# A change to a kernel

A Trainium2 kernel in raw Bass. Each change is traced through the code before it is run; then its result is given, and at the end why.

## The inputs

From the reference program:

~~~python
D_MODEL = 1024
BATCH = 1
SEQ = 1024
DEPTH = 2
N_MIXERS = 2
N_HEADS = 8
HEAD_DIM = 64
V_DIM = 2 * HEAD_DIM
Q_BLOCK = 128
ROPE_THETA = 10000.0
CONV_WIDTH = 3
D_FF = 2816
RMS_EPS = 1e-5
N_ATTN_LAYERS = (DEPTH + N_MIXERS - 1) // N_MIXERS
N_CONV_LAYERS = (DEPTH + N_MIXERS - 2) // N_MIXERS
kernel_name = 'hybrid_diffattn_shortconv_encoder'
_drawn_inputs = setup_inputs
def setup_inputs(seed: int = 0) -> dict:
    key = jax.random.key(seed)
    ks = jax.random.split(key, 24)
    def nrm(k, shape, scale):
        return jax.random.normal(k, shape, dtype=jnp.float32) * scale
    NA, NC, L = N_ATTN_LAYERS, N_CONV_LAYERS, DEPTH
    x = nrm(ks[0], (BATCH, SEQ, D_MODEL), 1.0)
    positions = jnp.broadcast_to(jnp.arange(SEQ, dtype=jnp.int32), (BATCH, SEQ))
    return {
        'x': x,
        'positions': positions,
        'attn_norm_g': 1.0 + nrm(ks[1], (NA, D_MODEL), 0.02),
        'attn_w_qkv': nrm(ks[2], (NA, D_MODEL, 3 * D_MODEL), D_MODEL ** -0.5),
        'attn_lambda_q1': nrm(ks[3], (NA, HEAD_DIM), 0.1),
        'attn_lambda_k1': nrm(ks[4], (NA, HEAD_DIM), 0.1),
        'attn_lambda_q2': nrm(ks[5], (NA, HEAD_DIM), 0.1),
        'attn_lambda_k2': nrm(ks[6], (NA, HEAD_DIM), 0.1),
        'attn_subln_g': 1.0 + nrm(ks[7], (NA, V_DIM), 0.02),
        'attn_w_o': nrm(ks[8], (NA, D_MODEL, D_MODEL), D_MODEL ** -0.5),
        'conv_norm_g': 1.0 + nrm(ks[9], (NC, D_MODEL), 0.02),
        'conv_w_in': nrm(ks[10], (NC, D_MODEL, 3 * D_MODEL), D_MODEL ** -0.5),
        'conv_w': nrm(ks[11], (NC, CONV_WIDTH, D_MODEL), CONV_WIDTH ** -0.5),
        'conv_w_out': nrm(ks[12], (NC, D_MODEL, D_MODEL), D_MODEL ** -0.5),
        'ffn_norm_g': 1.0 + nrm(ks[13], (L, D_MODEL), 0.02),
        'ffn_w_up': nrm(ks[14], (L, D_MODEL, 2 * D_FF), D_MODEL ** -0.5),
        'ffn_conv_w': nrm(ks[15], (L, CONV_WIDTH, 2 * D_FF), CONV_WIDTH ** -0.5),
        'ffn_conv_b': nrm(ks[16], (L, 2 * D_FF), 0.02),
        'ffn_w_down': nrm(ks[17], (L, D_FF, D_MODEL), D_FF ** -0.5),
        'final_norm_g': 1.0 + nrm(ks[18], (D_MODEL,), 0.02),
    }
def setup_inputs(seed=0):
    import zlib
    import numpy as np
    out = dict(_drawn_inputs(seed))
    spreads = {}
    factors = {'attn_lambda_q2': 35.789,
     'attn_subln_g': 2.86,
     'conv_norm_g': 2.721,
     'ffn_norm_g': 2.842,
     'ffn_conv_b': 2.929,
     'final_norm_g': 8.422}
    for name, (base, spread) in spreads.items():
        noise = np.random.default_rng([zlib.crc32(name.encode()), seed]).standard_normal(out[name].shape)
        drawn = base * np.exp(spread * noise) if base else spread * noise
        out[name] = __import__('jax').numpy.asarray(drawn.astype(out[name].dtype))
    for name, factor in factors.items():
        out[name] = (out[name] * factor).astype(out[name].dtype)
    return out
~~~

## The kernel

This version passes the check below. Parts that the changes do not touch are left out, as marked.

~~~python
from contextlib import ExitStack
import numpy as np
import concourse.bass as bass
from concourse import mybir
F32 = mybir.dt.float32
F32R = mybir.dt.float32r
I32 = mybir.dt.int32
ALU = mybir.AluOpType
ACT = mybir.ActivationFunctionType
AX_X = mybir.AxisListType.X
P = 128
D = 1024
S = 1024
KT = D // P
HALF = 512
DFF = 2816
FT = DFF // P
HEADS = 8
HD = 64
# ... lines 20 to 24 left out
SCALE = HD ** -0.5
# ... lines 26 to 35 left out
T_QKV = 0
T_WO = T_QKV + 3 * HEADS
# ... lines 38 to 45 left out
KP = KT // 2
DMA_SCRATCH = 1024
def wait(eng, sem, value):
    if isinstance(value, int) and value <= 0:
        return
    eng.wait_ge(sem, value)
def build(nc, x_in, positions, weights, ups, params_in, consts_in, lams_in, out):
    ctx = ExitStack()
    with ctx:
        def sb(name, shape, dt=F32, stack=ctx):
# ... lines 56 to 64 stand in the diff
        con = sb("con", [P, N_CONST])
        ones = sb("ones", [P, P])
        lam = sb("lam", [P, 8])
# ... lines 68 to 71 left out
        K = 1024
        XR = (nc.sbuf_base + 63) // 64 * 64
        AR = XR + 32 * K
        ER = AR + 168 * K
        def at(name, shape, where, dt=F32):
            return nc.alloc_sbuf_tensor_at(name, shape, dt, offset=where)
        X = at("X", [P, KT, S], XR)
        XGh = at("XGh", [P, KT, S], AR, F32R)
        XGl = at("XGl", [P, KT, S], AR + 32 * K, F32R)
        cu = at("cu", [P, S + 2], AR + 64 * K)
# ... lines 82 to 87 stand in the diff
        Wraw = [at(f"Wraw{t}", [P, 1024], ER + 8 * K * t + 4 * K) for t in range(2)]
        XB = [at(f"XB{t}", [P, 2, 7, HALF], AR + 28 * K * t, F32R) for t in range(KP)]
        XBf = [at(f"XBf{t}", [P, 2, 7, HALF], AR + 28 * K * t) for t in range(KP)]
        U1 = [at(f"U1_{t}", [P, 2, 4, HALF], AR + w * K, F32R) for t, w in enumerate((152, 112))]
        U1f = [at(f"U1f_{t}", [P, 2, 4, HALF], AR + w * K) for t, w in enumerate((152, 112))]
        U2 = [at(f"U2_{t}", [P, 2, 3, HALF], AR + w * K, F32R) for t, w in enumerate((140, 128))]
        U2f = [at(f"U2f_{t}", [P, 2, 3, HALF], AR + w * K) for t, w in enumerate((140, 128))]
        rawg = at("rawg", [P, S + 2], XR + 4 * K)
        rawv = at("rawv", [P, S + 2], XR + 4 * K + 4160)
        Tg = at("Tg", [P, S], XR + 4 * K + 8320)
        Tv = at("Tv", [P, S], XR + 8 * K + 8320)
        sP1, sP5, sU2 = (at(f"sP{t}", [P, HALF], XR + 12 * K + 8320 + 2 * K * t) for t in range(3))
        FR = at("FR", [P, S], XR + 28 * K)
        S4f = at("S4f", [P, HALF], ER + 16 * K)
        h_at = [144, 152, 160] + [8 * t for t in range(18)] + [144]
        Hs = [at(f"H{t}", [P, 2, S], AR + w * K, F32R) for t, w in enumerate(h_at)]
# ... lines 104 to 124 stand in the diff
        ot3 = sq[:, 0:1, 6 * P:8 * P]
        dg = cu[:, 0:QT * P]
        lams = cu[:, 0:4 * HD]
        def slot(s):
            return PS[:, s * 1024:(s + 1) * 1024]
        def gcol(norm, kt):
            return par[:, C_NORM + norm * KT + kt:C_NORM + norm * KT + kt + 1]
        w_in = [sem("w_in0"), sem("w_in1")]
        w_hi, w_lo, tile_done = sem("w_hi"), sem("w_lo"), sem("tile_done")
        x_in_sem = [sem(f"x_in{k}") for k in range(KT)]
# ... lines 135 to 141 stand in the diff
        N = [dict(x=sem(f"n{n}_x_final"), hi=sem(f"n{n}_hi"), lo=sem(f"n{n}_lo"), sq=sem(f"n{n}_sq"),
                  used=sem(f"n{n}_sq_used")) for n in range(5)]
        sum_done, sum_read, r_made, first_s3 = sem("norm_sum"), sem("norm_sum_read"), sem("norm_r"), sem("first_s3")
# ... lines 145 to 155 stand in the diff
        inv_done, co_done, a_done, t_done = sem("inverse_done"), sem("coef_done"), sem("a_done"), sem("t_done")
        ah_made, al_made = sem("ah_made"), sem("al_made")
        s0sq_done, dg_done = sem("s0sq_done"), sem("dg_done")
        pv_half = sem("pv_half")
        pv_done, o_copied, o_sq, ss_done = sem("pv_done"), sem("o_copied"), sem("o_squared"), sem("ss_done")
        ln_done, z_done, o_scaled = sem("ln_done"), sem("z_done"), sem("o_scaled")
        yh_made, yl_made = sem("yh_made"), sem("yl_made")
        c_free, cu_made, ct_mid, ct_made = sem("conv_mm_free"), sem("cu_made"), sem("ct_mid"), sem("ct_made")
        cy_made, cyh, cyl, c_pad = sem("cy_made"), sem("cyh_made"), sem("cyl_made"), sem("conv_pad")
        F = {k: sem(f"ffn_{k}") for k in ("a0", "a1", "b0", "b1", "sums", "hi", "lo", "mm", "out", "ev", "rn", "mid",
# ... lines 166 to 170 left out
        def load_tile(eng, n, s, cols=1024):
            wait(eng, tile_done, n - 1)
            eng.dma_start(Wraw[s][:, 0:cols], weights[bass.ds(n, 1), :, 0:cols].rearrange("a p n -> p (a n)")
                          ).then_inc(w_in[s], 16)
        def split_hi(act, n_half, s, cols=1024):
            act.wait_ge(w_in[s], 16 * (n_half + 1))
            act.activation(Wst[s][:, 0, 0:cols], Wraw[s][:, 0:cols], ACT.Copy).then_inc(w_hi, 1)
        def split_lo(pool, n, s, cols=1024):
            pool.wait_ge(w_hi, n + 1)
            pool.tensor_tensor(Wst[s][:, 1, 0:cols], Wraw[s][:, 0:cols], Wst[s][:, 0, 0:cols].bitcast(F32), ALU.subtract
                               ).then_inc(w_lo, 1)
# ... lines 182 to 187 left out
        def products(pe, ps, wh, wl, mh, ml, first, last):
            for w, m, begin in ((wh, mh, first), (wh, ml, False), (wl, mh, False)):
                for h in range(2):
                    ins = pe.matmul(ps[:, h * HALF:(h + 1) * HALF], w, m[:, h * HALF:(h + 1) * HALF],
                                    start=begin, stop=last and w is wl)
            return ins
        def full_job(pe, n, s, ps_slot, mh, ml, ready=None):
            pe.wait_ge(w_lo, n + 1)
            for kt in range(KT):
# ... lines 197 to 200 left out
                ins = products(pe, slot(ps_slot), Wst[s][:, 0, c], Wst[s][:, 1, c], mh[:, kt, :], ml[:, kt, :],
                               kt == 0, kt == KT - 1)
            ins.then_inc(tile_done, 1)
        def square_sum(pe, n):
            src = X[:, 0, :] if n in (1, 3) else acc[:, :]
            pe.wait_ge(N[n]["used"], KT - 1)
            for h in range(2):
                ins = pe.matmul(slot(3)[:, h * HALF:(h + 1) * HALF], ones[:, :], src[:, h * HALF:(h + 1) * HALF],
# ... lines 209 to 218 left out
        def norm_square(act, n, kt):
            x_ready(act, n, kt)
            wait(act, N[n]["used"], kt - 2)
            dst = acc[:, :] if kt == 0 else sq[:, kt % 2, :]
# ... lines 223 to 236 left out
        def norm_factor(act, n):
            act.preload_act_table_set("natural_log_exp_and_others")
            act.wait_ge(sum_done, n + 1)
            dst = FR if n in (1, 3) else R
# ... lines 241 to 273 left out
        def _(sp):
            sp.dma_start(X[:, 0, :], x_in[0]).then_inc(x_in_sem[0], 16)
# ... lines 276 to 279 left out
            for kt in range(1, KT):
                sp.dma_start(X[:, kt, :], x_in[kt]).then_inc(x_in_sem[kt], 16)
            load_tile(sp, 1, 1)
            sp.wait_ge(N[0]["lo"], KT)
            sp.wait_ge(N[0]["sq"], KT)
# ... lines 285 to 346 stand in the diff
            def up_a(l, p):
                f, s = F, p % 2
                sp.dma_start(U1f[s][:, 1, 0:4:3, :], ups[l * FT + p, :, 0:2, :]).then_inc(f[f"a{s}"], 16)
# ... lines 350 to 352 left out
            def dense(l, base, n):
                for kt in range(KT):
                    load_tile(sp, base + kt + 2, kt % 2, down_cols(base + kt + 2))
                    sp.wait_ge(N[n]["x"], kt + 1)
                    sp.dma_start(x_dram[kt], X[:, kt, :]).then_inc(x_st[kt], 16)
# ... lines 358 to 413 left out
            for kt in range(KT):
                sp.wait_ge(final_out, kt + 1)
                sp.dma_start(out[kt], X[:, kt, :]).then_inc(stored, 16)
            sp.wait_ge(stored, 16 * KT)
        @block.tensor
# ... lines 419 to 425 stand in the diff
            def qkv_pair(pair, first):
                for a in range(2):
                    h = pair * 2 + a
                    n = pair * 6 + a * 3
                    wait(pe, v_out, h)
                    full_job(pe, n, a, 0, XGh, XGl, (N[0]["hi"], N[0]["lo"]) if first and a == 0 else None)
                    wait(pe, rot_read, 2 * h - 1)
                    full_job(pe, n + 1, (a + 1) % 2, 1, XGh, XGl)
                    if first and a == 0:
                        square_sum(pe, 0)
                    wait(pe, rot_read, 2 * h)
                    full_job(pe, n + 2, a, 2, XGh, XGl)
# ... lines 438 to 441 left out
            pe.wait_ge(small_in, 48)
            qkv_pair(0, True)
            with pe.Fori(1, HEADS // 2) as pair:
# ... lines 445 to 460 stand in the diff
                wait(pe, al_made, i)
# ... lines 462 to 479 stand in the diff
                pe.wait_ge(dg_done, 2 * u + 2)
                wait(pe, ln_done, u)
                pe.matmul(slot(3)[:, HALF:HALF + 2 * P], ones[:, :], osq, start=True, stop=False)
                for t in range(2):
                    b = 2 * quarter + t
                    ins = pe.matmul(slot(3)[:, HALF + t * P:HALF + (t + 1) * P], ones[:, :],
                                    dg[:, b * P:(b + 1) * P], start=False, stop=t == 1)
                ins.then_inc(ss_done, 1)
            def dense_ahead(a, kts):
                pe.wait_ge(w_lo, T_WO + a + 1)
                pe.wait_ge(e_done, 2 * HEADS * QT)
                for kt in kts:
                    pe.wait_ge(yh_made, 4 * kt + 4)
                    pe.wait_ge(yl_made, 4 * kt + 4)
                    c = slice(kt * P, (kt + 1) * P)
                    ins = products(pe, slot(a), Wst[a][:, 0, c], Wst[a][:, 1, c], Yh[:, kt, :], Yl[:, kt, :],
                                   kt == 0, kt == KT - 1)
                if kt == KT - 1:
                    ins.then_inc(tile_done, 1)
            def step(h, ii, first=False, tail=False, parity=0):
                i = h * QT + ii
                if not tail:
# ... lines 502 to 516 stand in the diff
            pe.wait_ge(rot_read, 2 * HEADS - 1)
            run_steps(pe, step, 12)
            def dense(d, base):
                def one_of(n):
                    wait(pe, N[1 + 2 * d]["x"], n - 1)
                    full_job(pe, n + base, n % 2, n % 2, Yh, Yl, (cyh, cyl) if n == 0 else None)
# ... lines 523 to 536 left out
            def up_product(p, o, kps):
                role = (0, 2, 0, 1, 0, 2, 0)[o]
                ps = bank(p, role)
                for kp in kps:
                    wh, wl = up_weight(p, o, kp)
                    bh, bl = XB[kp][:, 0, o, :], XB[kp][:, 1, o, :]
                    begin = kp == 0 and o in (O_A11, O_S1, O_A12)
                    pe.matmul(ps, wh, bh, start=begin, stop=False, skip_group_check=True)
                    pe.matmul(ps, wh, bl, start=False, stop=False, skip_group_check=True)
                    ins = pe.matmul(ps, wl, bh, start=False, stop=kp == KP - 1, skip_group_check=True)
                return ins
            def ffn(l, base, n):
# ... lines 549 to 590 left out
                def down(j, tiles, first, last):
# ... lines 592 to 594 left out
                    for t in tiles:
# ... lines 596 to 598 left out
                        ins = products(pe, down_slot(j), Wst[s][:, 0, k], Wst[s][:, 1, k],
# ... lines 600 to 636 left out
        def _(act):
# ... lines 638 to 647 left out
                norm_square(act, 0, kt)
            def qkv_pair(pair, first):
                for a in range(2):
# ... lines 651 to 656 stand in the diff
                        if first and c == 1:
                            act.wait_ge(tab, 10)
                            act.activation(sin_r, sin_r, ACT.Sin).then_inc(sin_done, 1)
# ... lines 660 to 699 stand in the diff
                    q = (ii - 2) % QT
                    act.wait_ge(t_done, i - 1)
                    if q % 2 == 0:
                        wait(act, pv_done, h * 4 + (ii - 2) // 2 - 1)
                    act.activation(Ah[q // 2 % 2][:, :, q % 2 * P:(q % 2 + 1) * P],
                                   slot(2).rearrange("p (t n) -> p t n", n=P), ACT.Copy).then_inc(ah_made, 1)
                if not tail:
                    act.wait_ge(nb_done, 2 * i + 1)
                    wait(act, a_done, i - 1)
                    act.activation(P0[ii % 2], slot(0), ACT.Exp, bias=nb[:, 2 * (ii % 2):2 * (ii % 2) + 1],
                                   scale=-1.0, accum_out=rsum[:, 0, ii:ii + 1]).then_inc(e_done, 1)
                    act.wait_ge(nb_done, 2 * i + 2)
                    wait(act, t_done, i - 3)
                    act.activation(P1[ii % 4], slot(1), ACT.Exp, bias=nb[:, 2 * (ii % 2) + 1:2 * (ii % 2) + 2],
                                   scale=-1.0, accum_out=rsum[:, 1, ii:ii + 1]).then_inc(e_done, 1)
                if on(ii - 6, first, tail):
                    u = h * 4 + (ii - 6) // 2
                    act.wait_ge(ss_done, u + 1)
                    act.activation(z, slot(3)[:, HALF:HALF + 2 * P], ACT.Ln, scale=1.0 / VD).then_inc(ln_done, 1)
                    act.wait_ge(ln_done, u + 1)
                    act.activation(z, z, ACT.Exp, scale=-0.5).then_inc(z_done, 1)
                if on(ii - 5, first, tail):
                    u = h * 4 + (ii - 5) // 2
                    act.wait_ge(pv_done, u + 1)
                    wait(act, o_scaled, u)
                    act.activation(osb, slot(3)[:, 0:2 * P], ACT.Copy, scale=lam[:, 5:6]).then_inc(o_copied, 1)
                    wait(act, ss_done, u)
                    act.activation(osq, slot(3)[:, 0:2 * P], ACT.Square).then_inc(o_sq, 1)
                if on(ii - 8, first, tail):
                    u, uq = h * 4 + (ii - 8) // 2, (ii - 8) // 2
# ... lines 730 to 745 stand in the diff
                g, i = G[l], kt // 2
                act.wait_ge(N[n]["x"], kt + 1)
                if kt >= 6:
                    act.wait_ge(tile_done, (T_WO, T_COUT)[l] + KT)
                dst = XBf[i][:, 1, 0:5:4, :] if kt % 2 == 0 else XBf[i][:, 1, 3:6:2, :]
                act.activation(dst, X[:, kt, :].rearrange("p (a n) -> p a n", a=2), ACT.Copy, scale=gcol(n, kt)
# ... lines 752 to 754 left out
                if kt % 2 == 0:
                    act.wait_ge(g["t"], 5 * i + 2)
                    act.activation(XB[i][:, 0, 0:2, :], XBf[i][:, 1, 0:2, :], ACT.Copy).then_inc(N[n]["hi"], 1)
                else:
                    act.wait_ge(g["t"], 5 * i + 5)
                    act.activation(XB[i][:, 0, 2:7, :], XBf[i][:, 1, 2:7, :], ACT.Copy).then_inc(N[n]["hi"], 1)
# ... lines 761 to 793 left out
            def ffn(l, base, n):
# ... lines 795 to 799 left out
                def middle(p, kind):
                    act.wait_ge(f["rn"], nth(l, "rn", 2 * p + kind + 1))
                    wait(act, f["h"], nth(l, "h", p))
                    src = rawg if kind == 0 else rawv
                    act.activation(conv_ps(kind), src[:, 1:S + 1], ACT.Identity, bias=ffn_col(l, p, kind, 3),
                                   scale=ffn_col(l, p, kind, 1)).then_inc(f["mid"], 1)
# ... lines 806 to 867 left out
        def _(dve):
# ... lines 869 to 903 left out
            dve.wait_ge(r_made, 0 + 1)
            value_out(0)
            dve.wait_ge(sin_done, 2)
            dve.wait_ge(lam_exp, 1)
            dve.scalar_tensor_tensor(out=lam[:, 4:5], in0=lam[:, 3:4], scalar=-LAMBDA_INIT, in1=lam[:, 2:3],
                                     op0=ALU.add, op1=ALU.subtract).then_inc(lam_done, 1)
# ... lines 910 to 916 stand in the diff
                for q in range(4):
                    o, i = slice(32 * q, 32 * q + 32), slice(32 * (q ^ 1), 32 * (q ^ 1) + 32)
                    ins = dve.tensor_tensor(rot_b[o], slot(ps_slot)[i], sin_r[o], ALU.mult)
# ... lines 920 to 945 stand in the diff
                b = 2 * (ii % 2) + c
                dve.wait_ge(s_done, 2 * i + c + 1)
                dve.tensor_reduce(nb[:, b:b + 1], slot(c), axis=AX_X, op=ALU.min).then_inc(nb_done, 1)
            def step(h, ii, first=False, tail=False, parity=0):
                i = h * QT + ii
                if not tail:
                    minimum(i, ii, 0)
                if lagged(ii - 1, first, tail):
                    dve.wait_ge(e_done, 2 * i)
                    wait(dve, co_done, 2 * i - 2)
# ... lines 956 to 963 left out
                if lagged(ii - 2, first, tail):
                    q = (ii - 2) % QT
                    cols = slice(q % 2 * P, (q % 2 + 1) * P)
# ... lines 967 to 976 stand in the diff
                dve.tensor_tensor(X[:, kt, :], ps, X[:, kt, :], ALU.add).then_inc(N[norm]["x"], 1)
                if norm < 4 and kt:
                    norm_lo(dve, norm, kt - 1)
                elif norm == 4 and kt > 1:
                    norm_sum(dve, norm, kt - 1)
            def operands(l, n, kt):
# ... lines 983 to 985 left out
                def lo(a, b, count):
                    dve.wait_ge(N[n]["hi"], count)
                    dve.tensor_tensor(XB[i][:, 1, a:b, :], XBf[i][:, 1, a:b, :], XB[i][:, 0, a:b, :].bitcast(F32),
                                      ALU.subtract).then_inc(N[n]["lo"], 1)
                dve.wait_ge(g["cp"], kt + 1)
                if kt % 2 == 0:
                    for j in (O_T2, O_T1):
                        dve.tensor_tensor(o(j), o(O_T3), o(O_B11), ALU.subtract).then_inc(g["t"], 1)
# ... lines 994 to 1012 left out
            def ffn(l, base, n):
                f = F
                dve.wait_ge(N[n]["used"], KT - 1)
                for t in (rawg, rawv):
                    dve.memset(t[:, 0:1], 0.0)
                    ins = dve.memset(t[:, S + 1:S + 2], 0.0)
# ... lines 1019 to 1101 left out
            def conv_tile(ft):
# ... lines 1103 to 1117 left out
                dve.tensor_tensor(c_t, slot(2), R[:, :], ALU.mult).then_inc(c_free, 1)
# ... lines 1119 to 1121 left out
                dve.tensor_tensor(Yl[:, bass.ds(ft, 1), :], sq[:, 0:1, :], Yh[:, bass.ds(ft, 1), :].bitcast(F32),
                                  ALU.subtract).then_inc(cyl, 1)
# ... lines 1124 to 1129 left out
            dve.wait_ge(r_made, 4 + 1)
            for kt in range(KT):
                dve.scalar_tensor_tensor(out=X[:, kt, :], in0=X[:, kt, :], scalar=gcol(4, kt), in1=R[:, :],
                                         op0=ALU.mult, op1=ALU.mult).then_inc(final_out, 1)
        @block.gpsimd
# ... lines 1135 to 1155 stand in the diff
                if lagged(ii - 1, first, tail):
                    q = (ii - 1) % QT
                    pool.wait_ge(inv_done, i)
                    pool.tensor_tensor(coef[:, 1:2], coef[:, 0:1], lam[:, 4:5], ALU.mult).then_inc(co_done, 1)
                    pool.wait_ge(co_done, 2 * i - 1)
                    wait(pool, a_done, i - 1)
                    pool.tensor_tensor(coef[:, 3:4], coef[:, 1:2], rsum[:, 0, q:q + 1], ALU.mult).then_inc(co_done, 1)
                    wait(pool, dg_done, i - 1)
# ... lines 1164 to 1166 left out
                    wait(pool, ss_done, h * 4 + (ii - 9) // 2 + 2)
                    pool.tensor_tensor(dg[:, q * P:(q + 1) * P], con[:, C_EPSI:C_EPSI + P],
                                       coef[:, 2:3].to_broadcast([P, P]), ALU.mult).then_inc(dg_done, 1)
                if on(ii - 9, first, tail):
                    u, uq = h * 4 + (ii - 9) // 2, (ii - 9) // 2
                    dst = bass.ds(h + uq // 4, 1), slice(uq % 4 * 2 * P, (uq % 4 + 1) * 2 * P)
                    pool.wait_ge(yh_made, u + 1)
                    pool.tensor_tensor(Yl[:, dst[0], dst[1]], ot3, Yh[:, dst[0], dst[1]].bitcast(F32), ALU.subtract
                                       ).then_inc(yl_made, 1)
                if on(ii - 7, first, tail):
                    u = h * 4 + (ii - 7) // 2
# ... lines 1178 to 1189 stand in the diff
                if part == 0:
                    pool.wait_ge(f[f"b{s}"], nth(l, "b", 16 * (p // 2 + 1)))
                    pool.tensor_tensor(U1f[s][:, 1, O_S1, :], U2f[s][:, 1, 1, :], U2f[s][:, 1, 2, :], ALU.add
# ... lines 1193 to 1195 left out
                    pool.tensor_tensor(U1f[s][:, 1, O_S2, :], U1f[s][:, 1, O_S1, :], U1f[s][:, 1, O_A11, :], ALU.subtract
# ... lines 1197 to 1266 left out
def _down_tiles(w):
    out = np.zeros((len(CHUNKS), KT, P, D), np.float32)
    for c, (f0, f1) in enumerate(CHUNKS):
        part = w[f0 * P:f1 * P].reshape(f1 - f0, P, KT, P).transpose(2, 1, 0, 3)
# ... lines 1271 to 1275 left out
def kernel(x, positions, attn_norm_g, attn_w_qkv, attn_lambda_q1, attn_lambda_k1, attn_lambda_q2, attn_lambda_k2,
# ... lines 1277 to 1301 left out
    ins = {
# ... lines 1303 to 1309 left out
        args.append(nc.dram_tensor(name, v.shape, mybir.dt.from_np(v.dtype), kind="ExternalInput").ap())
# ... lines 1311 to 1314 left out
~~~

## The check

Each version is built for the chip and then run in the instruction-level simulator with its race detector on. The run must end, and the outputs must be finite and agree with the reference within bounds. A version can fail by a data race, a semaphore race, a deadlock, NaN or inf, wrong values, a read of memory that it has not written, or a refusal by the build. The simulator fills memory that was never written with NaN and refuses most reads of bytes that still belong to an earlier tile.

## Change 1, to the kernel above

~~~diff
--- before.py
+++ after.py
@@ -56,9 +56,9 @@
             return stack.enter_context(nc.sbuf_tensor(name, shape, dt))
         def sem(name):
             return ctx.enter_context(nc.semaphore(name))
-        q_dram = nc.dram_tensor("q_scratch", (HEADS, P, S), F32, kind="Internal").ap()
-        k_dram = nc.dram_tensor("k_scratch", (HEADS, P, S), F32, kind="Internal").ap()
-        v_dram = nc.dram_tensor("v_scratch", (HEADS, P, S), F32, kind="Internal").ap()
+        q_dram = [nc.dram_tensor(f"q{w}_scratch", (HEADS, P, S), F32, kind="Internal").ap() for w in ("h", "l")]
+        k_dram = [nc.dram_tensor(f"k{w}_scratch", (HEADS, P, S), F32, kind="Internal").ap() for w in ("h", "l")]
+        v_dram = [nc.dram_tensor(f"v{w}_scratch", (HEADS, P, S), F32, kind="Internal").ap() for w in ("h", "l")]
         x_dram = nc.dram_tensor("x_scratch", (KT, P, S), F32, kind="Internal").ap()
         h_dram = nc.dram_tensor("h_scratch", (FT, P, S), F32, kind="Internal").ap()
         par = sb("par", [P, N_PARAM])
@@ -82,6 +82,11 @@
         R = at("R", [P, S], AR + 80 * K)
         Yh = at("Yh", [P, KT, S], AR + 84 * K, F32R)
         Yl = at("Yl", [P, KT, S], AR + 116 * K, F32R)
+        Xr = at("Xr", [P, 4, S], XR + 16 * K, F32R)
+        Xf = at("Xf", [P, 4, S], XR + 16 * K)
+        Gf = at("Gf", [P, KT, S], AR)
+        Yhf = at("Yhf", [P, KT, S], AR + 84 * K)
+        Ylf = at("Ylf", [P, KT, S], AR + 116 * K)
         sq = at("sq", [P, 2, S], AR + 152 * K)
         acc = at("acc", [P, S], AR + 160 * K)
         Wst = [at(f"Wst{t}", [P, 2, 1024], ER + 8 * K * t, F32R) for t in range(2)]
@@ -104,21 +109,24 @@
         Hf = [at(f"Hf{t}", [P, S], AR + w * K + 4 * K) for t, w in enumerate(h_at)]
         PS = ctx.enter_context(nc.psum_tensor("PS", [P, 4096], F32))
         ident = con[:, C_IDENT:C_IDENT + P]
-        cos_r, sin_r, rot_a, rot_b, q_res, k_res, v_res, vt_res = (X[:, t, :] for t in range(KT))
+        cos_r, sin_r, rot_a, rot_b, q_res, k_res, v_res = (X[:, t, :] for t in range(KT - 1))
+        q_hl, k_hl, v_hl = ([Yh[:, t, :], Yl[:, t, :]] for t in range(3))
         P0 = [X[:, 0, :], X[:, 1, :]]
         P1 = [X[:, 2, :], X[:, 3, :], R[:, :], sq[:, 1, :]]
-        land = [X[:, 4 + r, :] for r in range(4)] + [acc[:, :]]
-        Kh = [[Yh[:, 6 + c, :] for c in range(2)], [XGh[:, c, :] for c in range(2)]]
-        Kl = [[Yl[:, 6 + c, :] for c in range(2)], [XGh[:, 2 + c, :] for c in range(2)]]
-        Q_later, Q_first = [XGh[:, 4, :], XGh[:, 5, :]], [Yh[:, 5, :], Yl[:, 5, :]]
-        V = [XGh[:, 6, :], XGh[:, 7, :]]
-        land_first = [sq[:, 0, :], sq[:, 1, :]]
+        def head_tiles(g, x, yh, yl):
+            k = [[[yh[:, 6 + c, :] for c in range(2)], [yl[:, 6 + c, :] for c in range(2)]],
+                 [[g[:, c, :] for c in range(2)], [g[:, 2 + c, :] for c in range(2)]]]
+            q = [[x[:, 0, :], x[:, 1, :]], [g[:, 4, :], g[:, 5, :]], [yh[:, 5, :], yl[:, 5, :]]]
+            v = [[x[:, 2, :], x[:, 3, :]], [g[:, 6, :], g[:, 7, :]]]
+            return k, q, v
+        KK, QQ, VV = head_tiles(XGh, Xr, Yh, Yl)
+        KKf, QQf, VVf = head_tiles(Gf, Xf, Yhf, Ylf)
         def is_first(h):
             return isinstance(h, int) and h == 0
         def is_last(h):
             return isinstance(h, int) and h == HEADS - 1
-        def Q_of(h):
-            return Q_first if is_first(h) else Q_later
+        def q_set(h, parity):
+            return 2 if is_first(h) else parity
         Ah = [XGl[:, 2 * b:2 * b + 2, :].rearrange("p a (t n) -> p (a t) n", n=2 * P) for b in range(2)]
         Al = [XGl[:, 4 + 2 * b:6 + 2 * b, :].rearrange("p a (t n) -> p (a t) n", n=2 * P) for b in range(2)]
         osq, osb, z, ot = (sq[:, 0, t * 2 * P:(t + 1) * 2 * P] for t in range(4))
@@ -135,7 +143,6 @@
         x_again = [sem(f"x_again{k}") for k in range(2)]
         x_st = [sem(f"x_stored{k}") for k in range(KT)]
         h_in = [sem(f"h_in{k}") for k in range(8)]
-        first_in = [sem("k_first"), sem("q_first"), sem("v_first")]
         small_in, ones_set, pos_in = sem("small_in"), sem("ones_set"), sem("pos_in")
         lam_ch = sem("lam_ch")
         stored = sem("stored")
@@ -145,11 +152,11 @@
         G = [dict(cp=sem(f"g{l}_copied"), t=sem(f"g{l}_t_made")) for l in range(2)]
         final_out = sem("final_out")
         v_out, rot_read, rot_sum = sem("v_out"), sem("rot_read"), sem("rot_sum")
-        vt_done, vt_out, q_out, k_out = sem("vt_done"), sem("vt_out"), sem("q_out"), sem("k_out")
+        vt_done, q_out, k_out = sem("vt_done"), sem("q_out"), sem("k_out")
         q_st, k_st, v_st = sem("q_stored"), sem("k_stored"), sem("v_stored")
         tab, sin_done = sem("rotary_tables"), sem("sin_done")
         lam_sum, lam_exp, lam_done = sem("lam_sum"), sem("lam_exp"), sem("lam_done")
-        land_in = [sem(f"landed{r}") for r in range(5)]
+        k_in, q_in, v_in = sem("k_landed"), sem("q_landed"), sem("v_landed")
         kh_made, kl_made, qh_made, ql_made = sem("kh_made"), sem("kl_made"), sem("qh_made"), sem("ql_made")
         vh_made, vl_made = sem("vh_made"), sem("vl_made")
         s_done, nb_done, e_done = sem("s_done"), sem("nb_done"), sem("e_done")
@@ -285,62 +292,68 @@
             sp.dma_start(rot_a.bitcast(I32), positions.partition_broadcast(P)).then_inc(pos_in, 16)
             def whole(dram, h):
                 return dram[bass.ds(h, 1)].rearrange("a p n -> p (a n)")
-            def load_part(dst, dram, h, c, landed):
-                for half in range(2):
-                    sp.dma_start(dst[half * HD:(half + 1) * HD, :],
-                                 dram[bass.ds(h, 1), c * HD:(c + 1) * HD, :].rearrange("a p n -> p (a n)")
-                                 ).then_inc(landed, 16)
+            def load_rows(dst, half, dram, h, c, landed):
+                sp.dma_start(dst[half * HD:(half + 1) * HD, :],
+                             dram[bass.ds(h, 1), c * HD:(c + 1) * HD, :].rearrange("a p n -> p (a n)")
+                             ).then_inc(landed, 16)
+            def load_k(h, parity):
+                for c in range(2):
+                    for w in range(2):
+                        for half in range(2):
+                            load_rows(KKf[parity][w][c], half, k_dram[w], h, c, k_in)
+            def load_q(h, qs):
+                for c in range(2):
+                    for w in range(2):
+                        load_rows(QQf[qs][c], w, q_dram[w], h, c, q_in)
+            def load_v(h, parity):
+                for w in range(2):
+                    sp.dma_start(VVf[parity][w], whole(v_dram[w], h)).then_inc(v_in, 16)
             def qkv_head(h, a):
                 n = h * 3
                 load_tile(sp, n + 2, a % 2)
                 load_tile(sp, n + 3, (a + 1) % 2)
-                sp.wait_ge(q_out, h + 1)
-                sp.dma_start(whole(q_dram, h), q_res).then_inc(q_st, 16)
+                sp.wait_ge(ql_made, h + 1)
+                for w in range(2):
+                    sp.dma_start(whole(q_dram[w], h), q_hl[w].bitcast(F32)).then_inc(q_st, 16)
                 load_tile(sp, n + 4, a % 2)
-                sp.wait_ge(vt_out, h + 1)
-                sp.dma_start(whole(v_dram, h), vt_res).then_inc(v_st, 16)
-                sp.wait_ge(k_out, h + 1)
-                sp.dma_start(whole(k_dram, h), k_res).then_inc(k_st, 16)
+                sp.wait_ge(vl_made, h + 1)
+                for w in range(2):
+                    sp.dma_start(whole(v_dram[w], h), v_hl[w].bitcast(F32)).then_inc(v_st, 16)
+                sp.wait_ge(kl_made, h + 1)
+                for w in range(2):
+                    sp.dma_start(whole(k_dram[w], h), k_hl[w].bitcast(F32)).then_inc(k_st, 16)
             for a in range(2):
                 qkv_head(a, a)
-            sp.wait_ge(r_made, 0 + 1)
-            sp.wait_ge(k_st, 16)
-            for c in range(2):
-                load_part(land_first[c], k_dram, 0, c, first_in[0])
-            sp.wait_ge(v_st, 16)
-            sp.dma_start(land[4], whole(v_dram, 0)).then_inc(first_in[2], 16)
-            for a in range(2):
-                qkv_head(2 + a, a)
-            sp.wait_ge(kl_made, 2)
-            sp.wait_ge(q_st, 16)
-            for c in range(2):
-                load_part(land_first[c], q_dram, 0, c, first_in[1])
-            with sp.Fori(2, HEADS // 2) as pair:
+            sp.wait_ge(k_st, 32)
+            load_k(0, 0)
+            sp.wait_ge(q_st, 32)
+            load_q(0, 2)
+            with sp.Fori(1, HEADS // 2) as pair:
                 for a in range(2):
                     qkv_head(pair * 2 + a, a)
-            sp.wait_ge(k_st, 16 * HEADS)
-            sp.wait_ge(q_st, 16 * HEADS)
-            sp.wait_ge(v_st, 16 * HEADS)
-            def load_k(h):
-                for c in range(2):
-                    sp.wait_ge(kl_made, 2 * h + c - 1)
-                    load_part(land[c], k_dram, h, c, land_in[c])
-            def load_q(h):
-                for c in range(2):
-                    sp.wait_ge(ql_made, 4 * h + c - 1)
-                    load_part(land[2 + c], q_dram, h, c, land_in[2 + c])
-            def load_v(h):
-                sp.wait_ge(vl_made, 2 * h)
-                sp.dma_start(land[4], whole(v_dram, h)).then_inc(land_in[4], 16)
-            load_k(1)
-            load_q(1)
-            load_v(1)
-            with sp.Fori(2, HEADS) as h:
-                load_k(h)
-                load_q(h)
-                load_v(h)
-            sp.wait_ge(kl_made, 2 * HEADS)
-            sp.wait_ge(ql_made, 4 * HEADS)
+            sp.wait_ge(k_st, 32 * HEADS)
+            sp.wait_ge(q_st, 32 * HEADS)
+            sp.wait_ge(v_st, 32 * HEADS)
+            def load_head(h, parity, first=False):
+                if not first:
+                    sp.wait_ge(s_done, 16 * (h - 1))
+                sp.wait_ge(k_in, 128 * h)
+                load_k(h, parity)
+                sp.wait_ge(q_in, 64 * h)
+                load_q(h, parity)
+                if not first:
+                    sp.wait_ge(pv_done, 4 * (h - 1))
+                sp.wait_ge(v_in, 32 * h)
+                load_v(h, parity)
+            sp.wait_ge(vt_done, HEADS)
+            load_v(0, 0)
+            sp.wait_ge(tile_done, T_WO)
+            load_head(1, 1, True)
+            with sp.Fori(1, HEADS // 2) as pair:
+                for a in range(2):
+                    load_head(pair * 2 + a, a)
+            sp.wait_ge(s_done, 16 * (HEADS - 1))
+            sp.wait_ge(pv_done, 4 * (HEADS - 1))
             sp.dma_start(X[:, 4:8, :], x_in[4:8].rearrange("k p n -> p k n")).then_inc(x_again[1], 16)
             sp.wait_ge(t_done, HEADS * QT)
             sp.dma_start(X[:, 0:4, :], x_in[0:4].rearrange("k p n -> p k n")).then_inc(x_again[0], 16)
@@ -419,7 +432,7 @@
         def _(pe):
             def v_transpose(h):
                 pe.wait_ge(v_out, h + 1)
-                wait(pe, vt_out, h)
+                wait(pe, vl_made, h)
                 for t in range(KT):
                     ins = pe.transpose(slot(3)[:, t * P:(t + 1) * P], v_res[:, t * P:(t + 1) * P], ident)
                 ins.then_inc(vt_done, 1)
@@ -445,16 +458,15 @@
                 qkv_pair(pair, False)
             def scores(h, i, q, parity):
                 for c in range(2):
-                    if q == 0:
-                        pe.wait_ge(kl_made, 2 * h + c + 1)
-                    if q % 4 == 0:
-                        pe.wait_ge(ql_made, 4 * h + q // 2 + c + 1)
+                    if q == 0 and c == 0:
+                        pe.wait_ge(k_in, 128 * (h + 1))
+                        pe.wait_ge(q_in, 64 * (h + 1))
                     wait(pe, e_done, 2 * i + c - 1)
                     for half in range(2):
                         cols = slice(half * HALF, (half + 1) * HALF)
-                        qs = Q_of(h)[c][:, q * P:(q + 1) * P]
-                        pe.matmul(slot(c)[:, cols], qs, Kh[parity][c][:, cols], start=True, stop=False)
-                        ins = pe.matmul(slot(c)[:, cols], qs, Kl[parity][c][:, cols], start=False, stop=True)
+                        qs = QQ[q_set(h, parity)][c][:, q * P:(q + 1) * P]
+                        pe.matmul(slot(c)[:, cols], qs, KK[parity][0][c][:, cols], start=True, stop=False)
+                        ins = pe.matmul(slot(c)[:, cols], qs, KK[parity][1][c][:, cols], start=False, stop=True)
                     ins.then_inc(s_done, 1)
             def transposes(i, q):
                 pe.wait_ge(a_done, i + 1)
@@ -462,18 +474,18 @@
                 for t in range(KT):
                     ins = pe.transpose(slot(2)[:, t * P:(t + 1) * P], P1[q % 4][:, t * P:(t + 1) * P], ident)
                 ins.then_inc(t_done, 1)
-            def values(h, u, quarter, part):
+            def values(h, u, quarter, part, parity):
                 b = quarter % 2
                 if part == 0:
                     pe.wait_ge(al_made, 2 * u + 2)
                     wait(pe, o_sq, u)
-                if quarter == 0:
-                    pe.wait_ge(vl_made, 2 * h + part + 1)
+                if quarter == 0 and part == 0:
+                    pe.wait_ge(v_in, 32 * (h + 1))
                 for t in range(4 * part, 4 * part + 4):
                     c = slice(t * P, (t + 1) * P)
                     for w, m in ((0, Ah[b]), (0, Al[b]), (1, Ah[b])):
                         first, last = t == 0 and w == 0 and m is Ah[b], t == KT - 1 and w == 1
-                        ins = pe.matmul(slot(3)[:, 0:2 * P], V[w][:, c], m[:, t, :], start=first, stop=last)
+                        ins = pe.matmul(slot(3)[:, 0:2 * P], VV[parity][w][:, c], m[:, t, :], start=first, stop=last)
                 ins.then_inc((pv_half, pv_done)[part], 1)
             def subln_sum(u, quarter):
                 pe.wait_ge(o_sq, u + 1)
@@ -502,15 +514,15 @@
                     scores(h, i, ii, parity)
                 if first and ii == 2:
                     pe.wait_ge(rot_read, 2 * HEADS)
-                    pe.wait_ge(vt_out, HEADS)
+                    pe.wait_ge(vl_made, HEADS)
                 if lagged(ii - 2, first, tail):
                     transposes(i - 2, (ii - 2) % QT)
                 if on(ii - 6, first, tail):
                     subln_sum(h * 4 + (ii - 6) // 2, (ii - 6) // 2 % 4)
                 if on(ii - 4, first, tail):
-                    values(h, h * 4 + (ii - 4) // 2, (ii - 4) // 2 % 4, 0)
+                    values(h, h * 4 + (ii - 4) // 2, (ii - 4) // 2 % 4, 0, parity if ii >= 4 else 1 - parity)
                 if on(ii - 5, first, tail):
-                    values(h, h * 4 + (ii - 5) // 2, (ii - 5) // 2 % 4, 1)
+                    values(h, h * 4 + (ii - 5) // 2, (ii - 5) // 2 % 4, 1, parity if ii >= 5 else 1 - parity)
                 if tail:
                     dense_ahead(*((0, (0, 1)), (0, (2, 3)), (0, (4, 5, 6)), (1, (0, 1, 2)), (1, (3, 4, 5, 6)))[ii - QT])
             pe.wait_ge(v_out, HEADS)
@@ -651,6 +663,13 @@
                     h = pair * 2 + a
                     for j in range(3):
                         c = 3 * a + j
+                        if j == 2:
+                            act.wait_ge(q_out, h + 1)
+                            wait(act, q_st, h * 32)
+                            act.activation(q_hl[0], q_res, ACT.Copy, scale=-SCALE).then_inc(qh_made, 1)
+                            act.wait_ge(vt_done, h + 1)
+                            wait(act, v_st, h * 32)
+                            act.activation(v_hl[0], slot(3), ACT.Copy).then_inc(vh_made, 1)
                         split_hi(act, pair * 3 + (c + 2) // 2, c % 2)
                         if first and c == 0:
                             norm_factor(act, 0)
@@ -660,40 +679,12 @@
                             act.activation(cos_r, cos_r, ACT.Sin).then_inc(sin_done, 1)
                             act.wait_ge(lam_sum, 4)
                             act.activation(lam[:, 2:4], lam[:, 0:2], ACT.Exp).then_inc(lam_exp, 1)
-                        if j == 2:
-                            act.wait_ge(vt_done, h + 1)
-                            wait(act, v_st, h * 16)
-                            act.activation(vt_res, slot(3), ACT.Copy).then_inc(vt_out, 1)
+                    act.wait_ge(k_out, h + 1)
+                    wait(act, k_st, h * 32)
+                    act.activation(k_hl[0], k_res, ACT.Copy).then_inc(kh_made, 1)
             for pair in range(HEADS // 2):
                 qkv_pair(pair, pair == 0)
-                if pair == 1:
-                    for c in range(2):
-                        act.wait_ge(first_in[0], 64)
-                        act.activation(Kh[0][c], land_first[c], ACT.Copy).then_inc(kh_made, 1)
-                if pair == 2:
-                    act.wait_ge(first_in[1], 64)
-                    for part in range(2):
-                        for c in range(2):
-                            cols = slice(part * HALF, (part + 1) * HALF)
-                            act.activation(Q_first[c][:, cols], land_first[c][:, cols], ACT.Copy, scale=-SCALE
-                                           ).then_inc(qh_made, 1)
             act.preload_act_table_set("natural_log_exp_and_others")
-            def k_hi(h, parity, c):
-                if not (isinstance(h, int) and h == 1):
-                    act.wait_ge(s_done, 16 * (h - 1))
-                act.wait_ge(land_in[c], 32 * h)
-                act.activation(Kh[parity][c], land[c], ACT.Copy).then_inc(kh_made, 1)
-            def q_hi(h, c, part):
-                cols = slice(part * HALF, (part + 1) * HALF)
-                if not (isinstance(h, int) and h == 1):
-                    act.wait_ge(s_done, 16 * h + c + 8 * part - 9)
-                act.wait_ge(land_in[2 + c], 32 * h)
-                act.activation(Q_later[c][:, cols], land[2 + c][:, cols], ACT.Copy, scale=-SCALE).then_inc(qh_made, 1)
-            def v_hi(h, part):
-                cols = slice(part * HALF, (part + 1) * HALF)
-                wait(act, (pv_half, pv_done)[part], 4 * h)
-                act.wait_ge(*((first_in[2], 16) if is_first(h) else (land_in[4], 16 * h)))
-                act.activation(V[0][:, cols], land[4][:, cols], ACT.Copy).then_inc(vh_made, 1)
             def step(h, ii, first=False, tail=False, parity=0):
                 i = h * QT + ii
                 if lagged(ii - 2, first, tail):
@@ -730,16 +721,6 @@
                     act.wait_ge(o_scaled, u + 1)
                     act.activation(Yh[:, bass.ds(h + uq // 4, 1), uq % 4 * 2 * P:(uq % 4 + 1) * 2 * P], ot3, ACT.Copy
                                    ).then_inc(yh_made, 1)
-                if tail:
-                    return
-                if ii in (3, 4):
-                    v_hi(h, ii - 3)
-                if ii in (0, 1) and not first:
-                    q_hi(h, ii, 1)
-                if ii in (1, 2) and not is_last(h):
-                    k_hi(h + 1, 1 - parity, ii - 1)
-                if ii in (4, 5) and not is_last(h):
-                    q_hi(h + 1, ii - 4, 0)
             act.wait_ge(lam_done, 2)
             run_steps(act, step, 14)
             def spread(l, n, kt, between=None):
@@ -910,7 +891,7 @@
             tabled(11, dve.tensor_tensor(cos_r, cos_r, R[:, :], ALU.mult))
             tabled(12, dve.scalar_tensor_tensor(out=sin_r, in0=sin_r, scalar=con[:, C_SIGN:C_SIGN + 1], in1=R[:, :],
                                                 op0=ALU.mult, op1=ALU.mult))
-            def rotate(n_done, n_rot, ps_slot, res, out_sem, h, st_sem, before, count):
+            def rotate(n_done, n_rot, ps_slot, res, out_sem, before, count):
                 dve.wait_ge(tile_done, n_done)
                 wait(dve, before, count)
                 dve.tensor_tensor(rot_a, slot(ps_slot), cos_r, ALU.mult).then_inc(rot_sum, 1)
@@ -920,26 +901,21 @@
                 ins.then_inc(rot_read, 1)
                 dve.wait_ge(rot_sum, n_rot)
                 dve.wait_ge(rot_read, n_rot)
-                wait(dve, st_sem, h * 16)
                 dve.tensor_tensor(res, rot_a, rot_b, ALU.add).then_inc(out_sem, 1)
             def qkv_head(h):
                 if not is_first(h):
                     value_out(h)
-                rotate(3 * h + 2, 2 * h + 1, 1, q_res, q_out, h, q_st, k_out, h)
-                rotate(3 * h + 3, 2 * h + 2, 2, k_res, k_out, h, k_st, q_out, h + 1)
-            def q_lo(h, c, part, src):
-                up, cols = slice(HD, P), slice(part * HALF, (part + 1) * HALF)
-                dve.wait_ge(qh_made, 4 * h + 2 * part + c + 1)
-                dst = Q_of(h)[c][up, cols]
-                dve.scalar_tensor_tensor(out=dst, in0=src[c][up, cols], scalar=-SCALE, in1=dst.bitcast(F32),
+                rotate(3 * h + 2, 2 * h + 1, 1, q_res, q_out, kl_made, h)
+                dve.wait_ge(qh_made, h + 1)
+                dve.scalar_tensor_tensor(out=q_hl[1], in0=q_res, scalar=-SCALE, in1=q_hl[0].bitcast(F32),
                                          op0=ALU.mult, op1=ALU.subtract).then_inc(ql_made, 1)
+                rotate(3 * h + 3, 2 * h + 2, 2, k_res, k_out, ql_made, h + 1)
+                dve.wait_ge(vh_made, h + 1)
+                dve.tensor_tensor(v_hl[1], slot(3), v_hl[0].bitcast(F32), ALU.subtract).then_inc(vl_made, 1)
+                dve.wait_ge(kh_made, h + 1)
+                dve.tensor_tensor(k_hl[1], k_res, k_hl[0].bitcast(F32), ALU.subtract).then_inc(kl_made, 1)
             qkv_head(0)
-            with dve.Fori(1, 6) as h:
-                qkv_head(h)
-            for part in range(2):
-                for c in range(2):
-                    q_lo(0, c, part, land_first)
-            with dve.Fori(6, HEADS) as h:
+            with dve.Fori(1, HEADS) as h:
                 qkv_head(h)
             dve.wait_ge(lam_done, 2)
             def minimum(i, ii, c):
@@ -967,10 +943,6 @@
                     dve.wait_ge(ah_made, i - 1)
                     dve.tensor_tensor(Al[q // 2 % 2][:, :, cols], slot(2).rearrange("p (t n) -> p t n", n=P),
                                       Ah[q // 2 % 2][:, :, cols].bitcast(F32), ALU.subtract).then_inc(al_made, 1)
-                if ii in (1, 2) and not first:
-                    q_lo(h, ii - 1, 1, land[2:4])
-                if ii in (5, 6) and not is_last(h):
-                    q_lo(h + 1, ii - 5, 0, land[2:4])
             run_steps(dve, step, 9)
             def add_and_norm(kt, ps, jobs, norm):
                 dve.wait_ge(tile_done, jobs)
@@ -1135,21 +1107,9 @@
         def _(pool):
             split_lo(pool, 0, 0)
             split_lo(pool, 1, 1)
-            def k_lo(h, parity, c, src):
-                pool.wait_ge(kh_made, 2 * h + c + 1)
-                pool.tensor_tensor(Kl[parity][c], src[c], Kh[parity][c].bitcast(F32), ALU.subtract).then_inc(kl_made, 1)
-            def v_lo(h, part):
-                cols = slice(part * HALF, (part + 1) * HALF)
-                pool.wait_ge(vh_made, 2 * h + part + 1)
-                pool.tensor_tensor(V[1][:, cols], land[4][:, cols], V[0][:, cols].bitcast(F32), ALU.subtract
-                                   ).then_inc(vl_made, 1)
-            for begin, end in ((1, 7), (7, T_WO // 2 + 1)):
-                with pool.Fori(begin, end) as pair:
-                    for a in range(2):
-                        split_lo(pool, pair * 2 + a, a)
-                for c in range(2):
-                    if begin == 1:
-                        k_lo(0, 0, c, land_first)
+            with pool.Fori(1, T_WO // 2 + 1) as pair:
+                for a in range(2):
+                    split_lo(pool, pair * 2 + a, a)
             pool.wait_ge(lam_done, 2)
             def step(h, ii, first=False, tail=False, parity=0):
                 i = h * QT + ii
@@ -1178,12 +1138,6 @@
                     pool.wait_ge(z_done, u + 1)
                     wait(pool, yl_made, u)
                     pool.tensor_tensor(ot, osb, z, ALU.mult).then_inc(o_scaled, 1)
-                if tail:
-                    return
-                if ii in (3, 4):
-                    v_lo(h, ii - 3)
-                if ii in (5, 6) and not is_last(h):
-                    k_lo(h + 1, 1 - parity, ii - 5, land)
             run_steps(pool, step, 15)
             def up_sums(l, p, part):
                 f, s = F, p % 2
~~~

### Trace

**Step 1, hunks in order.**
- DRAM scratch for q, k and v becomes an (h, l) pair each.
- New aliases: `Xr`/`Xf` over X[4:8], `Gf` over XGh, `Yhf`/`Ylf` over Yh/Yl.
- `q_hl`, `k_hl`, `v_hl` are Yh/Yl tiles 0, 1, 2. `KK`, `QQ`, `VV` replace `Kh`, `Kl`, `Q_of`, `V`; the landing tiles go.
- `first_in`, `vt_out`, `land_in` go; `k_in`, `q_in`, `v_in` arrive.
- SP stores split pairs and loads them straight into operand tiles.
- PE has new waits in `v_transpose`, `scores`, `values` and the `ii == 2` guard, and a parity argument.
- ACT splits hi parts in the projection phase, DVE the lo parts; Pool keeps only `split_lo` there.

**Step 2, aliases and layout.** `QQ[0]` is X[4], X[5]; `VV[0]` is X[6], X[7]. Set 1 is XGh[0..3] for K, XGh[4,5] for Q and XGh[6,7] for V. K set 0 is Yh/Yl[6,7]; Q set 2 is Yh[5], Yl[5]. `P0`, `P1` use X[0..3], R, sq[1], so none meet. `load_q` puts hi rows in partitions 0-63 and lo rows in 64-127; `load_k` puts the same 64 rows in both halves. The product is (qh+ql)·kh + (qh+ql)·kl, as before. DMA views are F32 on both sides, so nothing casts. `Xr` is never written under its own name; its bytes come through `Xf`, loaded with values ACT or DVE had already written as F32R. The Trainium skill does not say that the build refuses this.

**Step 3, projection order, head 0.** Could the new ACT waits before `split_hi` at `j == 2` form a cycle? For c = 0, 1, 2 the split tiles are 2, 3, 4. At j == 2 tiles 0..3 are split, so jobs 0..2 can run. `q_out` ≥ 1 needs tile_done 2, `sin_done` 2 and `lam_exp`, all issued by ACT at c = 1 or earlier. `vt_done` ≥ 1 needs `v_out` and the PE transpose. The call of `v_transpose` is in left-out lines; it is in or after this head's jobs, and those need only tiles already split. SP waits `ql_made` ≥ 1 before loading tile 4, and ACT gives `qh_made` before it asks for tile 4. DVE then runs q lo, the k rotation, v lo and k lo; ACT's `kh` waits `k_out`, which needs `ql_made` 1 and `tile_done` 3. There is no cycle. For head 1, c = 3, 4, 5 give tiles 5, 6, 7, the same offsets. For head 7, tiles 23, 24, 25; Pool's merged loop covers 2..25, equal to the old two loops.

**Step 4, read after write and overwrite on DVE.** The Trainium skill's Vector page states that a same-engine read after write is unsafe without a semaphore. DVE's `q_hl[1]` reads `q_res` it wrote itself. It first waits `qh_made`, and ACT issued that after `act.wait_ge(q_out, h + 1)`, so the write is covered. `k_hl[1]` is covered by `kh_made` likewise. `st_sem` was removed from `rotate`; stores no longer read `q_res` or `k_res`. The next q rotation waits `kl_made` h, the k rotation `ql_made` h+1; these follow the earlier adds, so `rot_a` and `rot_b` are free. Stores read Yh/Yl[0..2]; ACT waits `q_st`, `v_st`, `k_st` ≥ 32h, exactly the two stores per earlier head, and DVE's lo write comes after ACT's hi.

**Step 5, slot 3.** ACT reads it for `v_hl[0]`, DVE reads it after `vh_made`, and the next transpose waits `wait(pe, vl_made, h)`. The three engines are serial on those banks. The first attention write there is at ii = 4, behind `vl_made` ≥ 8 at ii = 2. DVE takes one PSUM input, which is legal.

**Step 6, early loads.** SP waits `k_st` ≥ 32 after issuing head 1's stores. Can head 1's increments fill head 0's count? Head 1's k stores follow `kl_made` 2, hence ACT's wait for 32 with only head 0 issued. The count is already complete then. q is the same. The removed `r_made` wait guarded the sq landing tiles, no longer used.

**Step 7, attention loads.** Bytes per head count 8·16 = 128, 4·16 = 64, 2·16 = 32, matching the waits. `load_v(0, 0)` follows all `vt_done` and `v_st` ≥ 256. Head 1 loads XGh after tile_done 24, its last projection reader. For h = 2: `s_done` ≥ 16 ends head 0's K reads; `pv_done` ≥ 4 ends its V reads. For h = 4: 48 and 12, heads 0..2 done. For h = 7: 96 and 24, heads 0..5 done, the last set 1 user being head 5. `k_in` ≥ 128h before the next group keeps the counts from mixing. SP's `pv_done` wait for h is met in head h-1 at ii = 3, before PE needs head h, so no hang.

**Step 8, reuse of Yh.** Head 0's output reaches Yh[0] during head 1. It depends on `pv_done`, hence `v_in`, hence SP's three store totals: staging is drained. Head 6's K in Yh/Yl[6,7] is read before its output lands there during head 7.

**Step 9, parity in `values`.** Part 0 at ii = 0, 2 belongs to the previous head, so `1 - parity`; at 4, 6 to this head. Part 1 at 1, 3 and 5, 7 agrees. In the tail, ii = 8..11 serve head 7's quarters 2 and 3 and need parity 1. Does `run_steps` pass it there? That helper is left out, and previously a tail value did not matter. With the default 0, PE would read X[6:8] while SP reloads them. The printed lines do not settle this.

**Step 10, end of attention.** X[4:8] is reloaded after `s_done` 112 and `pv_done` 28, which end head 6's reads of `QQ[0]` and `VV[0]`. Head 7 sits in XGh. X[0:4] still waits for all `t_done`.

**Step 11, weighing.** No printed line yields a fault. The riskiest new access is the direct DMA into `VV[0]` and `QQ[0]`, closed by `sp.wait_ge(s_done, 16 * (h - 1))` and `sp.wait_ge(pv_done, 4 * (h - 1))`. The remaining doubt is the tail parity and the F32R aliases. The forecast is a pass.

Verdict before the run: it passes the check (chance of passing: 75 in 100).

### Result

The version read memory that it had not written, or went out of bounds.

~~~text
RuntimeError: Attempt to read data for sbuf tensor Yh_54 (id: 19) accessed memory that's potentially conflicting with
  - Yhf_59 (line 77, 
~~~

## Trying a fix

The message, cut after "(line 77, ", says that a read through `Yh` (id 19) meets bytes belonging to `Yhf`. `Yhf` is a second tensor at `Yh`'s offset, `AR + 84 * K`, added by the change. SP's `load_k` and `load_q` write `KKf` and `QQf`, so bytes of `Yh[:, 5:8, :]` come to belong to `Yhf`. PE then reads them in `scores` through `KK` and `QQ`, whose handle is `Yh`, with no write through `Yh` between. The waits on `k_in` and `q_in` order the accesses but do not change the owner. `Ylf`, `Gf` and `Xf` repeat the slip, in `VVf` too. A repair can write and read each operand through one tensor. A `bitcast(F32)` at the DMA destination does so, as the stores already do, and keeps both DMA sides F32.

~~~diff
--- before.py
+++ after.py
@@ -84,8 +84,4 @@
         Yl = at("Yl", [P, KT, S], AR + 116 * K, F32R)
         Xr = at("Xr", [P, 4, S], XR + 16 * K, F32R)
-        Xf = at("Xf", [P, 4, S], XR + 16 * K)
-        Gf = at("Gf", [P, KT, S], AR)
-        Yhf = at("Yhf", [P, KT, S], AR + 84 * K)
-        Ylf = at("Ylf", [P, KT, S], AR + 116 * K)
         sq = at("sq", [P, 2, S], AR + 152 * K)
         acc = at("acc", [P, S], AR + 160 * K)
@@ -121,5 +117,4 @@
             return k, q, v
         KK, QQ, VV = head_tiles(XGh, Xr, Yh, Yl)
-        KKf, QQf, VVf = head_tiles(Gf, Xf, Yhf, Ylf)
         def is_first(h):
             return isinstance(h, int) and h == 0
@@ -294,5 +289,5 @@
                 return dram[bass.ds(h, 1)].rearrange("a p n -> p (a n)")
             def load_rows(dst, half, dram, h, c, landed):
-                sp.dma_start(dst[half * HD:(half + 1) * HD, :],
+                sp.dma_start(dst[half * HD:(half + 1) * HD, :].bitcast(F32),
                              dram[bass.ds(h, 1), c * HD:(c + 1) * HD, :].rearrange("a p n -> p (a n)")
                              ).then_inc(landed, 16)
@@ -301,12 +296,12 @@
                     for w in range(2):
                         for half in range(2):
-                            load_rows(KKf[parity][w][c], half, k_dram[w], h, c, k_in)
+                            load_rows(KK[parity][w][c], half, k_dram[w], h, c, k_in)
             def load_q(h, qs):
                 for c in range(2):
                     for w in range(2):
-                        load_rows(QQf[qs][c], w, q_dram[w], h, c, q_in)
+                        load_rows(QQ[qs][c], w, q_dram[w], h, c, q_in)
             def load_v(h, parity):
                 for w in range(2):
-                    sp.dma_start(VVf[parity][w], whole(v_dram[w], h)).then_inc(v_in, 16)
+                    sp.dma_start(VV[parity][w].bitcast(F32), whole(v_dram[w], h)).then_inc(v_in, 16)
             def qkv_head(h, a):
                 n = h * 3
~~~

Every operand tile is now written by DMA and read by PE through the same tensor, so the reads find their own bytes; addresses and semaphore counts stay as they were. Two risks remain. The build may object to an F32R operand whose tensor is written by a DMA as F32. The first fault may also have hidden the tail parity of `values`, which rests on the left-out `run_steps`. Neither is shown by a printed line, so a pass is somewhat likelier than not. Chance of passing: 58 in 100.

The patched version passed the check.

The patched version passed, which confirms the handle rule and shows that the build accepts the F32 `bitcast` as DMA destination; it was not run on a chip. The patch quiets the check: addresses, bytes, waits and counts are those of the failing version, and neither overlap nor any of the change is given up. No run tested the `QQ`, `KK` and `VV` hunks apart. The forecast's doubt about tail parity did not come true.

## Why change 1 failed

The rule that decides the case comes from the check's text and the message: most reads under one allocated tensor of bytes last written under another at the same address are refused. Before the change, the landing tiles were loaded and read under their own names, and the split operands were written by ACT, DVE or Pool under the names that PE read.

Only the checker objects. The Trainium skill's SBUF page describes an operand as one start address with step and count pairs. The values had been written as F32R by ACT and DVE before storing, and the waits on `k_in` and `q_in` order head 0's loads before its matmuls.

The trace in hindsight. Step 2 went wrong. It noticed that "`Xr` is never written under its own name; its bytes come through `Xf`", then asked only whether the build would refuse it. The check's text says that the simulator "refuses most reads of bytes that still belong to an earlier tile", and that rule was not applied. The pattern was not followed through the other aliases to their readers, although head 0 meets `Yh` first. Step 11's "No printed line yields a fault" and its forecast of a pass are false for the same reason. Step 7 also calls 128, 64 and 32 bytes; they are semaphore increments. Step 3 lists `tile_done` among the counts issued by ACT; PE raises it in `full_job`, from tiles that are already split, so that step's conclusion stands.

The printed code showed the difference. The older pair `XBf`/`XB` is safe because `lo` reads `XBf[i][:, 1, a:b, :]` and rewrites those bytes as `XB[i][:, 1, a:b, :]` before PE reads `XB`. The new loads have no such rewrite between DMA and matmul.

The counts recomputed in steps 3, 6, 7 and 10 hold. Step 9's doubt about tail parity is not this fault: the patched version leaves `values` and its parity arguments unchanged, and it passed.

To carry over. When a change loads data through a second tensor allocated at the same address, check that the reader uses the name of the last writer, or that a rewrite under the reader's name lies between; a `bitcast` of the one tensor keeps that name.
